# A change to a kernel

A Trainium2 kernel in Tile. Each change is traced through the code before it is run; then its result is given, and at the end why.

## The inputs

From the reference program:

~~~python
D_MODEL = 1024
BATCH = 1
SEQ = 512
DEPTH = 2
N_MIXERS = 2
N_CONV = (DEPTH + 1) // 2
N_ATTN = DEPTH // 2
CONV_WIDTH = 31
N_HEADS = 8
HEAD_DIM = D_MODEL // (2 * N_HEADS)
V_DIM = 2 * HEAD_DIM
Q_BLOCK = 128
NUM_BUCKETS = 32
MAX_EXACT = NUM_BUCKETS // 2
MAX_DISTANCE = 128
D_FF = int(math.ceil(8 * D_MODEL / 3 / 256) * 256)
PLE_DIM = 256
EPS = 1e-6
CHUNK = 64
A_HEADS = 8
A_HEAD_DIM = 64
A_WIDTH = A_HEADS * A_HEAD_DIM
IDX_HEADS = 8
IDX_DIM = 64
TOPK_MAX = 256
B_WIDTH = 512
B_GROUPS = 8
SHORT_CONV = 3
C_WIDTH = 512
POOL_WINDOWS = (2, 4, 8, 16)
C_GROUPS = len(POOL_WINDOWS)
C_GROUP_DIM = C_WIDTH // C_GROUPS
D_HEADS = 8
D_NOPE = 64
D_ROPE = 32
D_V = 64
Q_LORA = 384
KV_LORA = 256
ROPE_BASE = 10000.0
D_FF_2 = 2816
FFN_CONV = 3
LN_EPS = 1e-5
RMS_EPS = 1e-6
DN_ALPHA = (2 * DEPTH) ** 0.25
DN_BETA = (8 * DEPTH) ** -0.25
NEG = -1e30
EVEN_IN = sum(EVEN_SIZES)
EVEN_OUT = A_WIDTH + B_WIDTH
ODD_SIZES = (C_WIDTH, Q_LORA, KV_LORA, D_ROPE)
N_ODD = DEPTH // 2
def setup_inputs(seed=0):
    out = dict(first_inputs(seed))
    for name, value in second_inputs(seed + 1).items():
        if name != "x":
            out[name + "_2"] = value
    return out
def setup_inputs(seed=0):
    import zlib
    import numpy as np
    out = dict(_drawn_inputs(seed))
    spreads = {}
    factors = {'attn_lambda_k2': 2.992,
     'ple_norm_g': 3.713,
     'ada_b_2': 3.18,
     'ln_mix_g_2': 3.728,
     'ln_mix_b_2': 3.979,
     'ln_ffn_g_2': 3.982,
     'ln_ffn_b_2': 4.013,
     'q_norm_g_2': 8.0,
     'w_uq_2': 4.317,
     'kv_norm_g_2': 8.0}
    for name, (base, spread) in spreads.items():
        noise = np.random.default_rng([zlib.crc32(name.encode()), seed]).standard_normal(out[name].shape)
        drawn = base * np.exp(spread * noise) if base else spread * noise
        out[name] = __import__('jax').numpy.asarray(drawn.astype(out[name].dtype))
    for name, factor in factors.items():
        out[name] = (out[name] * factor).astype(out[name].dtype)
    return out
~~~

## The kernel

This version passes the check below. Parts that the changes do not touch are left out, as marked.

~~~python
# ... lines 1 to 4 stand in the diff
import concourse.bass as bass
import concourse.tile as tile
from concourse import mybir
F32 = mybir.dt.float32
F32R = mybir.dt.float32r
AF = mybir.ActivationFunctionType
OP = mybir.AluOpType
AX = mybir.AxisListType
P = 128
T = 512
NT = T // P
D = 1024
KD = D // P
# ... lines 18 to 20 left out
EPS = 1e-6
LN_EPS = 1e-5
NEG = -1e30
GONE = -3e38
ALPHA = 4.0 ** 0.25
LAMBDA_INIT = 0.8 - 0.6 * math.exp(-0.3)
# ... lines 27 to 32 stand in the diff
def _taps(w):
    k, n = w.shape
    return np.asarray(w).reshape(k, n // P, P).transpose(2, 1, 0).reshape(P, -1)
def _t5_bucket(n):
# ... lines 37 to 46 left out
def _wide(w, width, pair):
    w = np.asarray(w)
    k, n = w.shape
    g = k // P // pair
    return np.ascontiguousarray(w.reshape(g, pair, P, n // width, width).transpose(3, 0, 2, 1, 4))
def pack(I):
    f = {k: np.asarray(v) for k, v in I.items()}
# ... lines 54 to 61 stand in the diff
        A[f"gu{l}"] = np.ascontiguousarray(gu.reshape(2 * KF, P, KD, P))
        A[f"down{l}"] = _chunks(f["ffn_w_down"][l])
        A[f"pg{l}"] = _chunks(f["ple_w_gate"][l])
        A[f"pp{l}"] = _chunks(f["ple_w_proj"][l])
# ... lines 66 to 82 left out
    uq = f["w_uq_2"][0].reshape(384, 8, 96)
    uq = np.concatenate([uq, uq[:, :, 80:96], uq[:, :, 64:80]], 2).reshape(384, 1024)
# ... lines 85 to 97 left out
        ("dw", _taps(f["conv_dw_w"][0])), ("dwb", _cols(f["conv_dw_b"])),
# ... lines 99 to 111 left out
    at = 0
# ... lines 113 to 119 left out
    rb = f["rel_bias"].T[:, bucket[np.maximum(dist, 0)]]
# ... lines 121 to 123 left out
    inv = (np.float32(10000.0) ** (-np.arange(0, 32, 2, dtype=np.float32) / np.float32(32))).astype(np.float32)
    ang = (pos[None] * inv[:, None]).astype(np.float32)
    cs = np.zeros((P, T), np.float32)
    cs[64:96] = np.concatenate([np.cos(ang)] * 2, 0)
    cs[96:128] = np.concatenate([-np.sin(ang), np.sin(ang)], 0)
# ... lines 129 to 135 stand in the diff
    wp = ctx.enter_context(tc.tile_pool(name="wp", bufs=3))
    sm = ctx.enter_context(tc.tile_pool(name="sm", bufs=4))
    up = ctx.enter_context(tc.tile_pool(name="up", bufs=2 * KD))
    tp_ = ctx.enter_context(tc.tile_pool(name="tmps", bufs=7))
    ps = ctx.enter_context(tc.tile_pool(name="ps", bufs=1, space=bass.MemoryType.PSUM))
    def mm_bank():
        return ps.tile([P, T], F32, name="mm", bufs=3)
    def lg_bank():
        return ps.tile([P, T], F32, name="lg", bufs=2)
    def tp_bank():
        return ps.tile([P, T], F32, name="tp", bufs=2)
# ... lines 147 to 174 stand in the diff
        return lambda: pl.tile([P, T], F32R, name=name, bufs=bufs)
    def scope(name):
        return tc.tile_pool(name=name, bufs=1)
    def tmp():
        return tp_.tile([P, T], F32, name="tmp")
    def small(n):
        return sm.tile([P, n], F32, name=f"small{n}")
# ... lines 182 to 186 left out
    def pc(name, i=0):
        o = PAR[name] + i
        return par[:, o:o + 1]
# ... lines 190 to 196 left out
    def split(raw, shape, hname, lname):
        wh = wp.tile(shape, F32R, name=hname)
        act.activation(wh, raw, AF.Copy)
        wl = wp.tile(shape, F32R, name=lname)
# ... lines 201 to 209 stand in the diff
        pe.matmul(bank, wl, xh, start=False, stop=stop)
    def gemm(src, kc, xs):
        wh, wl = weight(src, kc)
# ... lines 213 to 219 stand in the diff
        banks = [mm_bank() for _ in range(NT // per)]
        parts = [banks[i // per][:, i % per * width:(i % per + 1) * width] for i in range(NT)]
        pieces, _, pair = src.shape[:3]
        for g in range(pieces):
            wh, wl = weight(src[g], pair, width)
            for a in range(pair):
                k = pair * g + a
                for i in range(NT):
                    s = slice(i * P, i * P + P)
                    first = k == 0 and i % per == 0
                    last = k == pair * pieces - 1 and i % per == per - 1
                    skip = per > 1
# ... lines 232 to 238 stand in the diff
        k = 0
        for kc in FSUB:
            wh, wl = weight(src[:, k:k + kc], kc)
            for a in range(kc):
                mm3(bank, wh[:, a], wl[:, a], xs[k + a][0], xs[k + a][1], k + a == 0, k + a == KF - 1)
# ... lines 244 to 246 left out
    class Sum:
        def __init__(self):
            self.t = None
            self.first = None
        def add(self, t):
            if self.first is None:
                self.first = t
            elif self.t is None:
                self.t = tp_.tile([P, T], F32, name="acc", bufs=2)
                dve.tensor_add(self.t, self.first, t)
            else:
                dve.tensor_add(self.t, self.t, t)
        def get(self):
            return self.first if self.t is None else self.t
    def square(src, total):
        q = tmp()
        act.activation(q, src, AF.Square)
        total.add(q)
    def rstd_cols(total, n, eps):
        bank = st_bank()
        t = total.get()
        for i in range(NT):
            pe.matmul(bank[:, i:i + 1], t[:, i * P:(i + 1) * P], ones[:, 0:1], start=True, stop=True)
        v = small(4)
        dve.tensor_scalar(v, bank[:, 0:NT], 1.0 / n, eps, op0=OP.mult, op1=OP.add)
        r = small(4)
        pool.tensor_tensor(r, v, half[:, 0:4], op=OP.pow)
        return r
    def spread(r):
        bank = st_bank()
        for i in range(NT):
            pe.matmul(bank[:, i * P:(i + 1) * P], r[:, i:i + 1].to_broadcast([P, P]), ident, start=True, stop=True)
        b = tp_.tile([P, T], F32, name="bc", bufs=2)
        act.activation(b, bank, AF.Copy)
        return b
    def scaled_pair(src, g, slot):
        hi, lo = slot(), slot()
        act.activation(hi, src, AF.Copy, scale=g)
        dve.scalar_tensor_tensor(lo, src, g, hi.bitcast(F32), op0=OP.mult, op1=OP.subtract)
        return hi, lo
    def pair(src, slot):
        hi, lo = slot(), slot()
        act.activation(hi, src, AF.Copy)
        dve.tensor_sub(lo, src, hi.bitcast(F32))
        return hi, lo
    def rms_inputs(gname, base=0):
        xs = [scaled_pair(h[:, c], pc(gname, base + c), uslot) for c in range(KD)]
        return xs
    def finish():
        for c in range(KD):
            sp.dma_start(out[:, c], h[:, c])
# ... lines 298 to 304 left out
    def ada(cond, n):
        for _ in range(n):
# ... lines 307 to 310 left out
            raw = wp.tile([P, D], F32, name="raw")
            sp.dma_start(raw, A["ada"][j])
            dve.scalar_tensor_tensor(raw, raw, 1.0, cond, op0=OP.mult, op1=OP.mult, accum_out=mod[:, j:j + 1])
    total = Sum()
    for c in range(KD):
        square(h[:, c], total)
    xs = rms_inputs("conv_g")
    rb = spread(rstd_cols(total, D, EPS))
    scp = ExitStack()
# ... lines 320 to 356 stand in the diff
        mb = tp_.tile([P, T], F32, name="bc", bufs=2)
        act.activation(mb, bank, AF.Copy)
        sq = Sum()
        for z in zs:
# ... lines 361 to 381 stand in the diff
        fp = scp.enter_context(scope("ffn"))
        cond = condition(fp)
        fs = []
        for c in range(KF):
            pg = gemm(A[f"gu{l}"][2 * c], KD, xs)
# ... lines 387 to 395 left out
        total = Sum()
# ... lines 397 to 402 left out
    def ple(l, total):
        xs = rms_inputs("ple_g", l * KD)
        rb = spread(rstd_cols(total, D, EPS))
        total = Sum()
        for c in range(KD):
# ... lines 408 to 411 left out
            dve.tensor_mul(g, bank, rb)
            act.activation(g, g, AF.Sigmoid)
            pool.tensor_mul(g, g, pp)
            dve.tensor_add(h[:, c], h[:, c], g)
            if l == 0:
# ... lines 417 to 427 stand in the diff
            pe.transpose(bank[:, i * P:(i + 1) * P], src(i), ident)
        return bank
    def halves(c):
        return slice(64 * c, 64 * c + 64), slice(64 - 64 * c, 128 - 64 * c)
    def q_stacks(bank, g, slot):
        out = []
        for c in range(2):
            a, b = halves(c)
            q = slot()
            ga = g if isinstance(g, float) else g[a]
            act.activation(q[a], bank[a], AF.Copy, scale=ga)
            dve.scalar_tensor_tensor(q[b], bank[a], ga, q[a].bitcast(F32), op0=OP.mult, op1=OP.subtract)
            out.append(q)
        return out
    def k_stacks(bank, g, slot):
        out = []
        for c in range(2):
            a, b = halves(c)
            hi, lo = slot(), slot()
            ga = g if isinstance(g, float) else g[a]
            for o in (a, b):
                act.activation(hi[o], bank[a], AF.Copy, scale=ga)
            for o in (a, b):
                dve.scalar_tensor_tensor(lo[o], bank[a], ga, hi[a].bitcast(F32), op0=OP.mult, op1=OP.subtract)
            out.append((hi, lo))
        return out
    def logits(q, k, i):
        w = P * (i + 1)
        bank = lg_bank()
        qi = q[:, i * P:(i + 1) * P]
        pe.matmul(bank[:, :w], qi, k[0][:, :w], start=True, stop=False)
        pe.matmul(bank[:, :w], qi, k[1][:, :w], start=False, stop=True)
        return bank
    class Weights:
        def __init__(self, pl, bufs=2):
            self.t = [[pl.tile([P, 2, n], F32R, name=f"wt{x}{n}", bufs=bufs) for n in (T, T // 2)] for x in range(2)]
        def part(self, x, j):
            return self.t[x][j // 2][:, j % 2, (j % 2) * P:]
        def put(self, i, w):
            bank = tp_bank()
            for j in range(i + 1):
                pe.transpose(bank[:, j * P:(j + 1) * P], w[:, j * P:(j + 1) * P], ident)
            b = bank.rearrange("p (j q) -> p j q", q=P)
            for g in range(i // 2 + 1):
                n = min(i + 1 - 2 * g, 2)
                s = slice((i - 2 * g) * P, (i - 2 * g + 1) * P)
                hi, lo = (self.t[x][g][:, 0:n, s] for x in range(2))
                act.activation(hi, b[:, 2 * g:2 * g + n], AF.Copy)
                dve.tensor_sub(lo, b[:, 2 * g:2 * g + n], hi.bitcast(F32))
        def values(self, vh, vl, a):
            bank = po_bank()
            s = slice(a * P, (a + 1) * P)
            for j in range(NT):
                o = bank[:, j * P:]
                pe.matmul(o, vh[:, j, s], self.part(0, j), start=j == 0, stop=False)
                pe.matmul(o, vh[:, j, s], self.part(1, j), start=False, stop=False)
                pe.matmul(o, vl[:, j, s], self.part(0, j), start=False, stop=j == NT - 1)
            return bank
    def v_tiles(pl, src, xs, rc=None, bufs=2):
        vh = pl.tile([P, NT, 256], F32R, name="vh", bufs=bufs)
        vl = pl.tile([P, NT, 256], F32R, name="vl", bufs=bufs)
# ... lines 489 to 497 left out
    def gemm_late(src, xs, k0, take):
        for lo, hi in ((0, k0), (k0, KD)):
            for c in range(KD):
                take(gemm(src[c][:, lo:hi], hi - lo, xs[lo:hi]), c, hi == KD)
            drain()
            yield
    xs = rms_inputs("attn_g")
# ... lines 505 to 515 left out
    gq = cst.tile([P, 2], F32, name="gq")
    dve.tensor_scalar(gq[:, 0:1], pc("qg"), 64.0 ** -0.5, None, op0=OP.mult)
    dve.tensor_scalar(gq[:, 1:2], pc("subg"), 1.0 - LAMBDA_INIT, None, op0=OP.mult)
    at = scp.enter_context(scope("attn"))
    def diff_qk(g):
        t = at.tile([P, NT, 8, 64], F32, name="qk", bufs=2)
        for b in range(2):
            for i, part in enumerate(gemm_wide(A["qkv"][4 * b + g], xs, 256)):
                x, q = t[:, i, 4 * b:4 * b + 4], tmp()
                act.activation(x, part.rearrange("p (c d) -> p c d", d=64), AF.Copy, scale=rc[:, i:i + 1])
                act.activation(q[:, :256], part, AF.Square, scale=rc[:, i:i + 1])
                ss, r = small(4), small(4)
                dve.tensor_reduce(ss, q[:, :256].rearrange("p (c d) -> p c d", d=64), axis=AX.X, op=OP.add)
                dve.tensor_scalar(ss, ss, 1.0 / 64, EPS, op0=OP.mult, op1=OP.add)
# ... lines 530 to 549 stand in the diff
                dve.tensor_scalar(mx[:, c:c + 1], mx[:, c:c + 1], -1.0, None, op0=OP.mult)
                act.activation(e[:, :w], e[:, :w], AF.Exp, bias=mx[:, c:c + 1], accum_out=sums[:, c:c + 1])
                es.append(e)
            r = small(2)
# ... lines 554 to 595 stand in the diff
    gam = cst.tile([P, 2, 2, 2, KD], F32, name="gam")
    mods = cst.tile([P, 2, 2, KD], F32, name="mods")
    def mcol(l, j, c, plus=False):
# ... lines 599 to 610 left out
    after = {(0, 0): (0, 3), (0, 1): (1, 0), (1, 0): (1, 3)}
# ... lines 612 to 619 left out
        dve.tensor_scalar(u, src, scale, shift, op0=OP.mult, op1=OP.add)
        return pair(u, uslot)
    xs = []
# ... lines 623 to 628 left out
    def post_norm(l, a, total):
        sq = center([h[:, c] for c in range(KD)], total)
        rb = spread(rstd_cols(sq, D, LN_EPS))
        xs = []
        for c in range(KD):
            dve.tensor_mul(h[:, c], h[:, c], rb)
            if (l, a) in after:
                xs.append(modulated(h[:, c], nxt[:, l, a, 0, c:c + 1], nxt[:, l, a, 1, c:c + 1]))
                pool.tensor_scalar(h[:, c], h[:, c], gam[:, l, a, 0, c:c + 1], gam[:, l, a, 1, c:c + 1],
                                   op0=OP.mult, op1=OP.add)
            else:
# ... lines 640 to 649 stand in the diff
        def conv3(bank, c):
            w = [par[:, fc + c * 3 + k:fc + c * 3 + k + 1] for k in range(3)]
            t = tmp()
            act.activation(t, bank, AF.Copy, scale=w[2])
            dve.scalar_tensor_tensor(t[:, 1:], bank[:, :T - 1], w[1], t[:, 1:], op0=OP.mult, op1=OP.add)
# ... lines 655 to 657 left out
        for c in range(KF):
# ... lines 659 to 662 left out
            fs.append(pair(v, slots(fp, "f", 2 * KF)))
        total = Sum()
        for c in range(KD):
# ... lines 666 to 677 stand in the diff
        dve.tensor_sub(lo[a], bank[a], hi[a].bitcast(F32))
    at = scp.enter_context(scope("dsa"))
    adist = at.tile([P, T], F32, name="adist")
    sp.dma_start(adist, A["adist"])
    wi = at.tile([P, NT, 8], F32, name="wi")
    masks = [at.tile([P, P * (i + 1)], F32, name=f"mask{i}") for i in range(NT)]
    ix_ = ExitStack()
    ix = ix_.enter_context(scope("index"))
    a, b = halves(0)
    bank = gemm(A["evqi"][4], KD, xs)
    kis = pair(bank, slots(ix, "kis", 2))
    qis = []
    for a in range(4):
        qis += q_stacks(gemm(A["evqi"][a], KD, xs), 1.0, slots(ix, "qis", 8))
    raw = wp.tile([P, KD, 8], F32, name="raw")
    sp.dma_start(raw, A["evwi"])
    wh, wl = split(raw, [P, KD, 8], "whi", "wlo")
    bank = mm_bank()
    for i in range(NT):
        s = slice(i * P, i * P + P)
        o = bank[:, i * 8:(i + 1) * 8]
        for k in range(KD):
            pe.matmul(o, xs[k][0][:, s], wh[:, k], start=k == 0, stop=False)
# ... lines 701 to 732 stand in the diff
        w = [pc("evc", 3 * c + k) for k in range(3)]
        t, y = tmp(), tmp()
        act.activation(t, cg, AF.Copy)
        dve.tensor_mul(t, t, xb)
        act.activation(y, t, AF.Copy, scale=w[2])
        dve.scalar_tensor_tensor(y[:, 1:], t[:, :T - 1], w[1], y[:, 1:], op0=OP.mult, op1=OP.add)
        dve.scalar_tensor_tensor(y[:, 2:], t[:, :T - 2], w[0], y[:, 2:], op0=OP.mult, op1=OP.add)
        dve.tensor_mul(y, y, bg)
        ys["b", c] = pair(y, slots(at, "yb", 8))
# ... lines 742 to 790 stand in the diff
            yk.append(ys["a", 3])
# ... lines 792 to 802 stand in the diff
    cos, sin = rope[64:96], rope[96:128]
    scale = 96.0 ** -0.5
    def latent(n, base, gname):
        sq = Sum()
# ... lines 807 to 812 left out
    kvl, rkv = latent(2, 3, "kvng")
    rkvb = spread(rkv)
    ql, rq = latent(3, 0, "qng")
    rqb = at.tile([P, T], F32, name="rqb")
    dve.tensor_copy(rqb, spread(rq))
    KB = [(at.tile([96, T], F32R, name=f"kbh{b}"), at.tile([96, T], F32R, name=f"kbl{b}")) for b in range(2)]
# ... lines 819 to 823 left out
    t = tmp()
    act.activation(t, gemm(A["odl"][5], KD, xs), AF.Copy)
    rotated(t)
    for kh, kl in KB:
# ... lines 828 to 869 stand in the diff
        sp.dma_start(raw, A["poolw"])
        act.activation(pw[0], raw, AF.Copy)
        dve.tensor_sub(pw[1], raw, pw[0].bitcast(F32))
    def pooled(g):
        bank = gemm(A["odc"][g], KD, xs)
# ... lines 875 to 886 left out
        sh, sl = pair(s0, slots(at, "pool", 2))
        bank = mm_bank()
        mm3(bank, pw[0][:, g], pw[1][:, g], sh, sl, True, True)
# ... lines 890 to 922 stand in the diff
    aps = {}
    for name, a in arrays.items():
# ... lines 925 to 931 stand in the diff
    nc, arrays = build(inputs)
    r = run_bass_kernel_spmd(nc, [arrays], core_ids=[0])
    o = np.asarray(r.results[0]["out"])
    return np.ascontiguousarray(o.transpose(2, 1, 0).reshape(1, T, D))
~~~

## The check

Each version is built for the chip and then run in the instruction-level simulator with its race detector on. The run must end, and the outputs must be finite and agree with the reference within bounds. A version can fail by a data race, a semaphore race, a deadlock, NaN or inf, wrong values, a read of memory that it has not written, or a refusal by the build. The simulator fills memory that was never written with NaN and refuses most reads of bytes that still belong to an earlier tile. Tile gives a tile its slot at its first write; tiles of one tag take their slots in the order in which the code first writes them, while other ready work may be reordered; a deadlock over slots is found when the kernel is built. The race detector takes semaphore waits and drains, with what follows from them, as order. Queue order serves between TensorE's matmuls and transposes, except in the row-tile case below; on another engine it does not order a compute instruction's write after an earlier compute instruction's read, whatever the distance. It also counts as data races, when nothing orders them, two engines on one PSUM bank and 32-partition quadrant, reads included; two matmuls from different row tiles of one tiling mode into one bank and quadrant; and two Pool instructions in which different Q7 cores both read or both write the same 16 partitions, the cores being counted from each operand's start partition. A wait on an engine's compute instruction covers its earlier compute instructions. Most reads of SBUF or PSUM bytes last written under another tensor's name are refused, padding included.

## Change 1, to the kernel above

~~~diff
--- before.py
+++ after.py
@@ -1,4 +1,4 @@
-import collections
+import heapq
 import math
 from contextlib import ExitStack
 import numpy as np
@@ -27,6 +27,11 @@
 TAPS = 31
 WINDOWS = (2, 4, 8, 16)
 FSUB = (8, 7, 7)
+LAG = (2, 2, 2)
+CONV_PE = (0,0,0,0,0,2,3,3)
+CONV_POOL = (12,12,12,12,12,10,6,4)
+WOFF = 50
+CONV_RATE = (2.4, 1.8)
 PAR = {}
 def _cols(v):
     return np.asarray(v).reshape(-1, P).T
@@ -54,8 +59,16 @@
     A = {}
     A["x"] = np.ascontiguousarray(f["x"][0].T.reshape(KD, P, T).transpose(1, 0, 2))
     A["p"] = np.ascontiguousarray(f["p"][:, 0].transpose(0, 2, 1).reshape(2, 2, P, T).transpose(0, 2, 1, 3))
-    ag = np.stack([np.arange(8) * P, np.arange(8) * P + D], 1).reshape(-1, 1) + np.arange(P)[None]
+    ag = np.stack([np.arange(8) * P + D, np.arange(8) * P], 1).reshape(-1, 1) + np.arange(P)[None]
     A["pw1"] = _chunks(f["conv_w_pw1"][0], ag.reshape(-1))
+    dw = f["conv_dw_w"][0]
+    for c in range(KD):
+        n = 8 * CONV_PE[c]
+        if n:
+            dg = np.zeros((n // 8, P, 8, P), np.float32)
+            for k in range(n):
+                dg[k // 8, np.arange(P), k % 8, np.arange(P)] = dw[k, c * P:(c + 1) * P]
+            A[f"dwd{c}"] = dg
     A["pw2"] = _chunks(f["conv_w_pw2"][0])
     for l in range(2):
         gu = np.stack([_chunks(f["ffn_w_gate"][l]), _chunks(f["ffn_w_up"][l])], 1)
@@ -129,7 +142,7 @@
     A["rope"] = cs
     A["icnt"] = np.stack([1.0 / np.minimum(pos + 1, w) for w in WINDOWS]).astype(np.float32)
     return A
-def emit(ctx, tc, A, out, stop=None):
+def emit(ctx, tc, A, out):
     nc = tc.nc
     pe, dve, act, pool, sp = nc.tensor, nc.vector, nc.scalar, nc.gpsimd, nc.sync
     cst = ctx.enter_context(tc.tile_pool(name="cst", bufs=1))
@@ -147,28 +160,25 @@
     def po_bank():
         return ps.tile([P, T], F32, name="po", bufs=1)
     st_bank = tp_bank
-    side = collections.deque()
-    pace = [0.0, 0.0, False]
-    def step():
-        pace[2] = True
-        while side:
-            try:
-                next(side[0])
-                break
-            except StopIteration:
-                side.popleft()
-        pace[2] = False
+    side = []
+    clock = [0, 0, False]
+    def later(t, f, *a):
+        heapq.heappush(side, (t, clock[1], f, a))
+        clock[1] += 1
+    def run_due():
+        clock[2] = True
+        while side and side[0][0] <= clock[0]:
+            _, _, f, a = heapq.heappop(side)
+            f(*a)
+        clock[2] = False
     def pump():
-        if pace[2]:
-            return
-        pace[1] += pace[0]
-        while pace[1] >= 1.0 and side:
-            step()
-            pace[1] -= 1.0
-        pace[1] = min(pace[1], 1.0)
+        if not clock[2]:
+            clock[0] += 1
+            run_due()
     def drain():
         while side:
-            step()
+            clock[0] = max(clock[0], side[0][0])
+            run_due()
     def uslot():
         return up.tile([P, T], F32R, name="u")
     def slots(pl, name, bufs):
@@ -201,9 +211,10 @@
         dve.tensor_sub(wl, raw, wh.bitcast(F32))
         return wh, wl
     def weight(src, kc, n=P):
-        raw = wp.tile([P, kc, n], F32, name="raw")
-        sp.dma_start(raw, src)
-        return split(raw, [P, kc, n], "whi", "wlo")
+        with tc.high_priority(offset=WOFF):
+            raw = wp.tile([P, kc, n], F32, name="raw")
+            sp.dma_start(raw, src)
+            return split(raw, [P, kc, n], "whi", "wlo")
     def mm3(bank, wh, wl, xh, xl, start, stop):
         pe.matmul(bank, wh, xh, start=start, stop=False)
         pe.matmul(bank, wh, xl, start=False, stop=False)
@@ -213,7 +224,8 @@
         bank = mm_bank()
         for k in range(kc):
             mm3(bank, wh[:, k], wl[:, k], xs[k][0], xs[k][1], k == 0, k == kc - 1)
-        pump()
+            if k % 4 == 3 or k == kc - 1:
+                pump()
         return bank
     def gemm_wide(src, xs, width=T):
         per = T // width
@@ -232,7 +244,8 @@
                     pe.matmul(parts[i], xs[k][0][:, s], wh[:, a], start=first, stop=False, skip_group_check=skip)
                     pe.matmul(parts[i], xs[k][1][:, s], wh[:, a], start=False, stop=False, skip_group_check=skip)
                     pe.matmul(parts[i], xs[k][0][:, s], wl[:, a], start=False, stop=last, skip_group_check=skip)
-            pump()
+                if a % 2:
+                    pump()
         return parts
     def gemm_down(src, xs):
         bank = mm_bank()
@@ -320,37 +333,86 @@
     sc = scp.enter_context(scope("conv"))
     zs = []
     total = Sum()
+    lane = [0.0, 0.0]
+    def queue(which, f, *a):
+        lane[which] = max(lane[which], clock[0] + 1) + 1.0 / CONV_RATE[which]
+        later(lane[which], f, *a)
+    def tap_dve(z, a, c, k):
+        s = TAPS - 1 - k
+        dve.scalar_tensor_tensor(z[:, s:], a[:, :T - s], pc("dw", c * TAPS + k), z[:, s:], op0=OP.mult, op1=OP.add)
+    def tap_pool(y, a, c, k):
+        s = TAPS - 1 - k
+        p = sc.tile([P, T], F32, name="prod", bufs=8)
+        act.activation(p[:, :T - s], a[:, :T - s], AF.Copy, scale=pc("dw", c * TAPS + k))
+        pool.tensor_add(y[:, s:], y[:, s:], p[:, :T - s])
+    def tap_first(y, a, c, k):
+        s = TAPS - 1 - k
+        if s:
+            pool.memset(y[:, :s], 0.0)
+        act.activation(y[:, s:], a[:, :T - s], AF.Copy, scale=pc("dw", c * TAPS + k))
+    def tap_pe(c, hi, lo):
+        bank = mm_bank()
+        n = 8 * CONV_PE[c]
+        for g in range(CONV_PE[c]):
+            wh, wl = weight(A[f"dwd{c}"][g], 8)
+            for k in range(8):
+                o = 8 * g + k
+                mm3(bank, wh[:, k], wl[:, k], hi[:, o:o + T], lo[:, o:o + T], o == 0, o == n - 1)
+                if k % 4 == 3:
+                    pump()
+        return bank
+    on_pe = []
     for c in range(KD):
-        pa = gemm(A["pw1"][2 * c], KD, xs)
-        pg = gemm(A["pw1"][2 * c + 1], KD, xs)
+        pg = gemm(A["pw1"][2 * c], KD, xs)
         g = tmp()
         dve.tensor_mul(g, pg, rb)
         act.activation(g, g, AF.Sigmoid, bias=pc("b1", 8 + c))
-        a = tmp()
+        pa = gemm(A["pw1"][2 * c + 1], KD, xs)
+        a = sc.tile([P, T], F32, name="a", bufs=5)
         dve.tensor_mul(a, pa, rb)
         dve.scalar_tensor_tensor(a, a, pc("b1", c), g, op0=OP.add, op1=OP.mult)
         z = sc.tile([P, T], F32, name="z", bufs=KD)
+        zs.append(z)
+        k0, k1 = 8 * CONV_PE[c], 8 * CONV_PE[c] + CONV_POOL[c]
+        if k0:
+            hi, lo = (sc.tile([P, T + TAPS - 1], F32R, name=f"pad{x}", bufs=3) for x in range(2))
+            for x in (hi, lo):
+                pool.memset(x[:, :TAPS - 1].bitcast(F32), 0.0)
+            act.activation(hi[:, TAPS - 1:], a, AF.Copy)
+            dve.tensor_sub(lo[:, TAPS - 1:], a, hi[:, TAPS - 1:].bitcast(F32))
+            on_pe.append((c, hi, lo))
+        y = None
+        if k1 > k0:
+            y = sc.tile([P, T], F32, name="y", bufs=4)
+            queue(1, tap_first, y, a, c, k0)
+            for k in range(k0 + 1, k1):
+                queue(1, tap_pool, y, a, c, k)
         act.activation(z, a, AF.Identity, bias=pc("dwb", c), scale=pc("dw", c * TAPS + TAPS - 1))
-        for k in range(TAPS - 1):
-            s = TAPS - 1 - k
-            dve.scalar_tensor_tensor(z[:, s:], a[:, :T - s], pc("dw", c * TAPS + k), z[:, s:],
-                                     op0=OP.mult, op1=OP.add)
-        zs.append(z)
-        total.add(z)
+        for k in range(k1, TAPS - 1):
+            queue(0, tap_dve, z, a, c, k)
+        def merge(z, y):
+            dve.tensor_add(z, z, y)
+        if y is not None:
+            later(max(lane), merge, z, y)
+        if not k0:
+            later(max(lane) + 0.1, total.add, z)
+    banks = [(c, tap_pe(c, hi, lo)) for c, hi, lo in on_pe]
+    drain()
+    for c, bank in banks:
+        dve.tensor_add(zs[c], zs[c], bank)
+        total.add(zs[c])
     ppd = [nc.dram_tensor(f"ppd{l}", [KD, P, T], F32).ap() for l in range(2)]
     def ple_proj(l):
         ph = []
         for k in range(2):
             raw = tmp()
             sp.dma_start(raw, A["p"][l][:, k])
-            ph.append(pair(raw, slots(sc, "p", 8)))
+            ph.append(pair(raw, slots(sc, "p", 4)))
         for c in range(KD):
             bank = gemm(A[f"pp{l}"][c], 2, ph)
             t = tmp()
             act.activation(t, bank, AF.Copy)
             sp.dma_start(ppd[l][c], t)
-    ple_proj(0)
-    ple_proj(1)
     def center(zs, total):
         bank = st_bank()
         pe.matmul(bank, means, total.get(), start=True, stop=True)
@@ -361,21 +423,21 @@
             dve.tensor_sub(z, z, mb)
             square(z, sq)
         return sq
+    ple_proj(0)
     sq = center(zs, total)
     rb = spread(rstd_cols(sq, D, EPS))
     xs = []
     for c, z in enumerate(zs):
         dve.tensor_mul(z, z, rb)
         act.activation(z, z, AF.Silu, bias=pc("clb", c), scale=pc("clg", c))
-        xs.append(pair(z, slots(sc, "y", 2 * KD)))
+        xs.append(pair(z, uslot))
+    ple_proj(1)
     total = Sum()
     for c in range(KD):
         bank = gemm(A["pw2"][c], KD, xs)
         dve.scalar_tensor_tensor(h[:, c], bank, pc("b2", c), h[:, c], op0=OP.add, op1=OP.add)
         square(h[:, c], total)
     scp.close()
-    if stop == "mix0":
-        return finish()
     def swiglu(l, total):
         xs = rms_inputs("ffn_g", l * KD)
         rb = spread(rstd_cols(total, D, EPS))
@@ -417,11 +479,7 @@
                 square(h[:, c], total)
         return total
     total = swiglu(0, total)
-    if stop == "ffn0":
-        return finish()
     total = ple(0, total)
-    if stop == "ple0":
-        return finish()
     def flipped(src):
         bank = tp_bank()
         for i in range(NT):
@@ -530,20 +588,20 @@
                 pool.tensor_tensor(r, ss, half[:, 0:4], op=OP.pow)
                 dve.tensor_mul(x, x, r[:, :, None].to_broadcast([P, 4, 64]))
         return t
-    def diff_head(head, qk, vh, vl):
+    def diff_head(t0, head, qk, vh, vl):
         s = head % 2
         strip = at.tile([P, T], F32, name="strip", bufs=2)
         sp.dma_start(strip, A["bias"][head])
-        qs = q_stacks(flipped(lambda i: qk[:, i, 2 * s:2 * s + 2]), gq[:, 0:1], slots(at, "qs", 4))
-        ks = k_stacks(flipped(lambda i: qk[:, i, 4 + 2 * s:6 + 2 * s]), pc("kg"), slots(at, "ks", 6))
-        yield
-        wt = Weights(at)
-        for i in range(NT):
+        d = {}
+        def stacks():
+            d["q"] = q_stacks(flipped(lambda i: qk[:, i, 2 * s:2 * s + 2]), gq[:, 0:1], slots(at, "qs", 4))
+            d["k"] = k_stacks(flipped(lambda i: qk[:, i, 4 + 2 * s:6 + 2 * s]), pc("kg"), slots(at, "ks", 6))
+        def softmax(i):
             w = P * (i + 1)
             es = []
             sums, mx = small(2), small(2)
             for c in range(2):
-                bank = logits(qs[c], ks[c], i)
+                bank = logits(d["q"][c], d["k"][c], i)
                 e = tmp()
                 dve.tensor_tensor_reduce(out=e[:, :w], in0=bank[:, :w], in1=strip[:, T - w:], scale=1.0, scalar=-3e38,
                                          op0=OP.add, op1=OP.max, accum_out=mx[:, c:c + 1])
@@ -554,42 +612,50 @@
             dve.reciprocal(r, sums)
             dve.tensor_scalar(es[1][:, :w], es[1][:, :w], r[:, 1:2], neglam, op0=OP.mult, op1=OP.mult)
             dve.scalar_tensor_tensor(es[0][:, :w], es[0][:, :w], r[:, 0:1], es[1][:, :w], op0=OP.mult, op1=OP.add)
-            wt.put(i, es[0])
-            yield
-        bank = wt.values(vh, vl, s)
-        sq = Sum()
-        square(bank, sq)
-        rb = spread(rstd_cols(sq, P, EPS))
-        o = at.tile([P, T], F32, name="of", bufs=7)
-        dve.scalar_tensor_tensor(o, bank, gq[:, 1:2], rb, op0=OP.mult, op1=OP.mult)
-        of.append(o)
-        yield
+            d["e", i] = es[0]
+        def turn(i):
+            if i == 0:
+                d["wt"] = Weights(at)
+            d["wt"].put(i, d["e", i])
+        def values():
+            d["o"] = d["wt"].values(vh, vl, s)
+            d["sq"] = Sum()
+            square(d["o"], d["sq"])
+        def stat():
+            d["r"] = rstd_cols(d["sq"], P, EPS)
+        def out():
+            rb = spread(d["r"])
+            o = at.tile([P, T], F32, name="of", bufs=7)
+            dve.scalar_tensor_tensor(o, d["o"], gq[:, 1:2], rb, op0=OP.mult, op1=OP.mult)
+            of.append(o)
+        later(t0, stacks)
+        for i in range(NT):
+            later(t0 + LAG[0] + i, softmax, i)
+            later(t0 + LAG[0] + LAG[1] + i, turn, i)
+        t1 = t0 + LAG[0] + LAG[1] + 3
+        later(t1 + LAG[2], values)
+        later(t1 + LAG[2] + 1, stat)
+        later(t1 + LAG[2] + 2, out)
     of = []
-    pace[0] = 2.0
     for g in range(4):
         qk = diff_qk(g)
         vh, vl = v_tiles(at, A["qkv"][8 + g], xs, rc)
-        drain()
+        if g == 3:
+            while len(of) < 6:
+                pump()
         for s in range(2):
-            side.append(diff_head(2 * g + s, qk, vh, vl))
+            diff_head(clock[0] + 1 + 6 * s, 2 * g + s, qk, vh, vl)
     os = [pair(o, uslot) for o in of]
     total = Sum()
     def take(bank, c, last):
         dve.tensor_add(h[:, c], h[:, c], bank)
         if last:
             square(h[:, c], total)
-    pace[0] = 1.5
     for _ in gemm_late(A["wo"], os, 6, take):
         os += [pair(o, uslot) for o in of[6:]] if len(os) == 6 else []
     scp.close()
-    if stop == "mix1":
-        return finish()
     total = swiglu(1, total)
-    if stop == "ffn1":
-        return finish()
     ple(1, total)
-    if stop == "ple1":
-        return finish()
     modp = cst.tile([P, 96], F32, name="modp")
     dve.tensor_add(mod, mod, par[:, PAR["adab"]:PAR["adab"] + 96])
     dve.tensor_scalar(modp, mod, 1.0, None, op0=OP.add)
@@ -640,10 +706,6 @@
                 g, b = (("mixg", "mixb"), ("lfg", "lfb"))[a]
                 dve.tensor_scalar(h[:, c], h[:, c], pc(g, l * KD + c), pc(b, l * KD + c), op0=OP.mult, op1=OP.add)
         return xs
-    def plain(l, a):
-        for c in range(KD):
-            dve.tensor_scalar(h[:, c], h[:, c], 1.0 / ALPHA, None, op0=OP.mult)
-        finish()
     def conv_ffn(l, xs):
         fp = scp.enter_context(scope("ffn"))
         fc = PAR[f"fc{l}"]
@@ -666,12 +728,17 @@
             residual(gemm_down(A[f"dn{l}"][c], fs), c, mcol(l, 5, c, True), total)
         scp.close()
         return post_norm(l, 1, total)
-    def soft_weights(wt, i, e, w, src, bias, scale=1.0):
+    def soft_weights(e, w, src, bias, scale=1.0):
         s, r = small(1), small(1)
         act.activation(e[:, :w], src, AF.Exp, bias=bias, scale=scale, accum_out=s)
         dve.reciprocal(r, s)
         dve.tensor_scalar(e[:, :w], e[:, :w], r, None, op0=OP.mult)
-        wt.put(i, e)
+        return e
+    def head_times(t0, softmax, turn, values):
+        for i in range(NT):
+            later(t0 + i, softmax, i)
+            later(t0 + LAG[1] + i, turn, i)
+        later(t0 + LAG[1] + 3 + LAG[2], values)
     def half_pair(bank, s, hi, lo):
         a = halves(s)[0]
         act.activation(hi[a], bank[a], AF.Copy)
@@ -701,32 +768,36 @@
             pe.matmul(o, xs[k][1][:, s], wh[:, k], start=False, stop=False)
             pe.matmul(o, xs[k][0][:, s], wl[:, k], start=False, stop=k == KD - 1)
     act.activation(wi.rearrange("p a b -> p (a b)"), bank[:, :32], AF.Copy, scale=8.0 ** -0.5 * 64.0 ** -0.5)
-    def selection():
-        dve.memset(masks[0], 0.0)
-        dve.memset(masks[0][0:64, 64:128], NEG)
-        scores = {}
-        for i in (1, 2, 3):
-            w = P * (i + 1)
-            sc = scores[i] = ix.tile([P, T], F32, name="score", bufs=3)
-            for hd in range(8):
-                bank = logits(qis[hd], kis, i)
-                r = tmp()
-                act.activation(r[:, :w], bank[:, :w], AF.Relu)
-                if hd:
-                    dve.scalar_tensor_tensor(sc[:, :w], r[:, :w], wi[:, i, hd:hd + 1], sc[:, :w],
-                                             op0=OP.mult, op1=OP.add)
-                else:
-                    dve.tensor_scalar(sc[:, :w], r[:, :w], wi[:, i, 0:1], None, op0=OP.mult)
-                yield
+    scores = {}
+    def score(i, hd):
+        w = P * (i + 1)
+        if hd == 0:
+            scores[i] = ix.tile([P, T], F32, name="score", bufs=3)
+        sc = scores[i]
+        bank = logits(qis[hd], kis, i)
+        r = tmp()
+        act.activation(r[:, :w], bank[:, :w], AF.Relu)
+        if hd:
+            dve.scalar_tensor_tensor(sc[:, :w], r[:, :w], wi[:, i, hd:hd + 1], sc[:, :w], op0=OP.mult, op1=OP.add)
+        else:
+            dve.tensor_scalar(sc[:, :w], r[:, :w], wi[:, i, 0:1], None, op0=OP.mult)
+        if hd == 7:
             dve.memset(sc[0:64, w - 64:w], NEG)
-        for i in (1, 2, 3):
-            w, sc = P * (i + 1), scores[i]
-            for _ in range(16):
-                top = small(8)
-                dve.max(out=top, in_=sc[:, :w])
-                dve.match_replace(out=sc[:, :w], in_to_replace=top, in_values=sc[:, :w], imm_value=GONE)
-                yield
+    def best(i, n):
+        w, sc = P * (i + 1), scores[i]
+        top = small(8)
+        dve.max(out=top, in_=sc[:, :w])
+        dve.match_replace(out=sc[:, :w], in_to_replace=top, in_values=sc[:, :w], imm_value=GONE)
+        if n == 15:
             dve.tensor_scalar(masks[i], sc[:, :w], -2e38, NEG, op0=OP.is_gt, op1=OP.mult)
+    dve.memset(masks[0], 0.0)
+    dve.memset(masks[0][0:64, 64:128], NEG)
+    t0 = clock[0] + 1
+    for i in (1, 2, 3):
+        for hd in range(8):
+            later(t0 + (8 * i - 8 + hd) // 4, score, i, hd)
+        for n in range(16):
+            later(t0 + 2 * i + (16 * i - 16 + n) // 3, best, i, n)
     ys = {}
     def short_conv(c):
         bg, cg, xb = (gemm(A["evb"][4 * a + c], KD, xs) for a in range(3))
@@ -742,49 +813,54 @@
     def dsa_qk(a):
         qs = q_stacks(gemm(A["evqk"][a], KD, xs), 0.125, slots(dp, "qs", 4))
         return qs, k_stacks(gemm(A["evqk"][4 + a], KD, xs), 1.0, slots(dp, "ks", 6))
-    def dsa_heads(a, qs, ks, vh, vl):
-        y = (at.tile([P, T], F32R, name="ya", bufs=6), at.tile([P, T], F32R, name="ya", bufs=6)) \
-            if a < 3 else (uslot(), uslot())
-        for s in range(2):
-            wt = Weights(dp)
-            for i in range(NT):
-                w = P * (i + 1)
-                e, mx = tmp(), small(1)
-                dve.scalar_tensor_tensor(e[:, :w], adist[:, T - w:], -(2.0 ** -(2 * a + s + 1)), masks[i],
-                                         op0=OP.mult, op1=OP.add)
-                bank = logits(qs[s], ks[s], i)
-                dve.tensor_tensor_reduce(out=e[:, :w], in0=bank[:, :w], in1=e[:, :w], scale=1.0, scalar=-3e38,
-                                         op0=OP.add, op1=OP.max, accum_out=mx)
-                dve.tensor_scalar(mx, mx, -1.0, None, op0=OP.mult)
-                soft_weights(wt, i, e, w, e[:, :w], mx)
-                yield
-            half_pair(wt.values(vh, vl, a % 2), s, *y)
-            yield
-        ys["a", a] = y
-    side.append(selection())
-    pace[0] = 8.0
+    ya = {}
+    def dsa_head(t0, a, s, qs, ks, vh, vl):
+        d = {}
+        def softmax(i):
+            w = P * (i + 1)
+            e, mx = tmp(), small(1)
+            dve.scalar_tensor_tensor(e[:, :w], adist[:, T - w:], -(2.0 ** -(2 * a + s + 1)), masks[i],
+                                     op0=OP.mult, op1=OP.add)
+            bank = logits(qs[s], ks[s], i)
+            dve.tensor_tensor_reduce(out=e[:, :w], in0=bank[:, :w], in1=e[:, :w], scale=1.0, scalar=-3e38,
+                                     op0=OP.add, op1=OP.max, accum_out=mx)
+            dve.tensor_scalar(mx, mx, -1.0, None, op0=OP.mult)
+            d[i] = soft_weights(e, w, e[:, :w], mx)
+        def turn(i):
+            if i == 0:
+                d["wt"] = Weights(dp)
+            d["wt"].put(i, d[i])
+        def values():
+            if s == 0:
+                ya[a] = (at.tile([P, T], F32R, name="ya", bufs=6), at.tile([P, T], F32R, name="ya", bufs=6)) \
+                    if a < 3 else (uslot(), uslot())
+            half_pair(d["wt"].values(vh, vl, a % 2), s, *ya[a])
+            if s == 1:
+                ys["a", a] = ya[a]
+        head_times(t0, softmax, turn, values)
     short_conv(0)
     short_conv(1)
     drain()
     ix_.close()
     dp_ = ExitStack()
     dp = dp_.enter_context(scope("dsattn"))
-    pace[0] = 2.0
     for a in range(4):
         if a % 2 == 0:
             v = v_tiles(dp, A["evv"][a // 2], xs)
         qk = dsa_qk(a)
         if a in (1, 3):
             short_conv(2 + a // 2)
-        drain()
-        side.append(dsa_heads(a, *qk, *v))
+        if a == 3:
+            while len(ys) < 7:
+                pump()
+        for s in range(2):
+            dsa_head(clock[0] + 2 + 4 * s, a, s, *qk, *v)
     total = Sum()
     def take(bank, c, last):
         if last:
             residual(bank, c, mcol(0, 2, c, True), total)
         else:
             dve.scalar_tensor_tensor(h[:, c], bank, mcol(0, 2, c, True), h[:, c], op0=OP.mult, op1=OP.add)
-    pace[0] = 1.5
     yk = [ys["b", c] for c in range(4)] + [ys["a", a] for a in range(3)]
     for _ in gemm_late(A["evo"], yk, 7, take):
         if len(yk) == 7:
@@ -792,11 +868,7 @@
     dp_.close()
     scp.close()
     xs = post_norm(0, 0, total)
-    if stop == "smix0":
-        return plain(0, 0)
     xs = conv_ffn(0, xs)
-    if stop == "sffn0":
-        return plain(0, 1)
     at = scp.enter_context(scope("mla"))
     rope = at.tile([P, T], F32, name="rope")
     sp.dma_start(rope, A["rope"])
@@ -828,42 +900,51 @@
         act.activation(kh[64:96], t[64:96], AF.Copy)
         dve.tensor_sub(kl[64:96], t[64:96], kh[64:96].bitcast(F32))
     ys = {}
-    def mla_heads(a, vh, vl):
-        kb = gemm(A["uk"][a], 2, kvl)
-        kn = at.tile([P, T], F32, name="kn", bufs=1)
-        dve.tensor_mul(kn, kb, rkvb)
-        y = (at.tile([P, T], F32R, name="yd", bufs=4), at.tile([P, T], F32R, name="yd", bufs=4)) \
-            if a < 2 else (uslot(), uslot())
-        for s in range(2):
-            head = 2 * a + s
+    def mla_pair(t0, a, vh, vl):
+        d = {}
+        def keys():
+            d["kn"] = at.tile([P, T], F32, name="kn", bufs=1)
+            dve.tensor_mul(d["kn"], gemm(A["uk"][a], 2, kvl), rkvb)
+        def query(s):
             kh, kl = KB[s]
+            kn = d["kn"]
             act.activation(kh[0:64], kn[64 * s:64 * s + 64], AF.Copy)
             dve.tensor_sub(kl[0:64], kn[64 * s:64 * s + 64], kh[0:64].bitcast(F32))
-            qb = gemm(A["uq"][head], 3, ql)
             t = tmp()
-            dve.tensor_mul(t, qb, rqb)
+            dve.tensor_mul(t, gemm(A["uq"][2 * a + s], 3, ql), rqb)
             rotated(t)
             qh, qlo = at.tile([96, T], F32R, name="qh", bufs=2), at.tile([96, T], F32R, name="ql", bufs=2)
             act.activation(qh, t[0:96], AF.Copy)
             dve.tensor_sub(qlo, t[0:96], qh.bitcast(F32))
-            yield
-            wt = Weights(at, 1)
-            for i in range(NT):
-                w = P * (i + 1)
-                q = slice(i * P, (i + 1) * P)
-                bank = lg_bank()
-                pe.matmul(bank[:, :w], qh[:, q], kh[:, :w], start=True, stop=False)
-                pe.matmul(bank[:, :w], qh[:, q], kl[:, :w], start=False, stop=False)
-                pe.matmul(bank[:, :w], qlo[:, q], kh[:, :w], start=False, stop=True)
-                dve.memset(bank[0:64, w - 64:w], NEG)
-                mx = small(1)
-                dve.tensor_reduce(mx, bank[:, :w], axis=AX.X, op=OP.max)
-                dve.tensor_scalar(mx, mx, -scale, None, op0=OP.mult)
-                soft_weights(wt, i, tmp(), w, bank[:, :w], mx, scale)
-                yield
-            half_pair(wt.values(vh, vl, a % 2), s, *y)
-            yield
-        ys["d", a] = y
+            d["q", s] = qh, qlo
+        def softmax(s, i):
+            kh, kl = KB[s]
+            qh, qlo = d["q", s]
+            w = P * (i + 1)
+            q = slice(i * P, (i + 1) * P)
+            bank = lg_bank()
+            pe.matmul(bank[:, :w], qh[:, q], kh[:, :w], start=True, stop=False)
+            pe.matmul(bank[:, :w], qh[:, q], kl[:, :w], start=False, stop=False)
+            pe.matmul(bank[:, :w], qlo[:, q], kh[:, :w], start=False, stop=True)
+            dve.memset(bank[0:64, w - 64:w], NEG)
+            mx = small(1)
+            dve.tensor_reduce(mx, bank[:, :w], axis=AX.X, op=OP.max)
+            dve.tensor_scalar(mx, mx, -scale, None, op0=OP.mult)
+            d[s, i] = soft_weights(tmp(), w, bank[:, :w], mx, scale)
+        def turn(s, i):
+            if i == 0:
+                d["wt", s] = Weights(at, 1)
+            d["wt", s].put(i, d[s, i])
+        def values(s):
+            if s == 0:
+                ys["d", a] = (at.tile([P, T], F32R, name="yd", bufs=4), at.tile([P, T], F32R, name="yd", bufs=4)) \
+                    if a < 2 else (uslot(), uslot())
+            half_pair(d["wt", s].values(vh, vl, a % 2), s, *ys["d", a])
+        later(t0, keys)
+        for s in range(2):
+            t = t0 + 1 + 6 * s
+            later(t, query, s)
+            head_times(t + 2, lambda i, s=s: softmax(s, i), lambda i, s=s: turn(s, i), lambda s=s: values(s))
     pw = at.tile([P, 4, P], F32R, name="pwh"), at.tile([P, 4, P], F32R, name="pwl")
     def pool_weights():
         raw = wp.tile([P, 4, P], F32, name="raw")
@@ -890,33 +971,29 @@
         ys["c", g] = scaled_pair(bank, pc("pscale", g), slots(at, "yc", 4) if g < 2 else uslot)
     pool_weights()
     v = v_tiles(at, A["uv"][0], kvl, rkv, 1)
-    side.append(mla_heads(0, *v))
-    side.append(mla_heads(1, *v))
-    pace[0] = 6.0
+    mla_pair(clock[0] + 1, 0, *v)
+    mla_pair(clock[0] + 13, 1, *v)
     for g in range(4):
         pooled(g)
     drain()
     v = v_tiles(at, A["uv"][1], kvl, rkv, 1)
-    side.append(mla_heads(2, *v))
-    side.append(mla_heads(3, *v))
+    mla_pair(clock[0] + 1, 2, *v)
+    mla_pair(clock[0] + 13, 3, *v)
     total = Sum()
     def take(bank, c, last):
         if last:
             residual(bank, c, mcol(1, 2, c, True), total)
         else:
             dve.scalar_tensor_tensor(h[:, c], bank, mcol(1, 2, c, True), h[:, c], op0=OP.mult, op1=OP.add)
-    pace[0] = 3.0
     yk = [ys["c", g] for g in range(4)] + [ys["d", a] for a in range(2)]
     for _ in gemm_late(A["odo"], yk, 6, take):
         if len(yk) == 6:
             yk += [ys["d", a] for a in (2, 3)]
     scp.close()
     xs = post_norm(1, 0, total)
-    if stop == "smix1":
-        return plain(1, 0)
     conv_ffn(1, xs)
     return finish()
-def build(I, stop=None):
+def build(I):
     import concourse.bacc as bacc
     nc = bacc.Bacc("TRN2", target_bir_lowering=False, num_devices=1)
     arrays = pack(I)
@@ -925,7 +1002,7 @@
         aps[name] = nc.dram_tensor(f"in_{name}", a.shape, F32, kind="ExternalInput").ap()
     out = nc.dram_tensor("out", [P, KD, T], F32, kind="ExternalOutput").ap()
     with tile.TileContext(nc) as tc, ExitStack() as ctx:
-        emit(ctx, tc, aps, out, stop)
+        emit(ctx, tc, aps, out)
     return nc, {f"in_{k}": v for k, v in arrays.items()}
 def kernel(**inputs):
     from concourse.bass_utils import run_bass_kernel_spmd
~~~

### Trace

1. The diff, in order.
   - Constants and `pack`: `LAG`, `CONV_PE`, `CONV_POOL`; the `pw1` halves are swapped; diagonal matrices `dwd5..7`.
   - `side` becomes a heap on a clock. `weight` gets `high_priority`. `gemm` and `gemm_wide` pump inside their k loops.
   - Conv: taps split over DVE, ACT plus Pool, and PE. Tags `a` 5, `y` 4, `prod` 8, `pad0`/`pad1` 3, `p` 4. The post-norm pairs move to `u`.
   - Differential attention, DSA scores and heads, and MLA become timed tasks. The `stop` exits go.

2. Data of the conv. `ag` now puts gate columns (`+ D`) first, and `pg` reads `pw1[2*c]`, so the halves match. For c=5, n=16 gives `dwd5` shape (2,128,8,128); `[g]` fits raw `[P, 8, P]`. `hi` has 542 columns with 30 in front. Tap o reads `hi[:, o:o+512]`, which is a[t-(30-o)], the same shift as `s = TAPS-1-k`. Largest o is 23, end 535, inside 542. Columns 0..29 come from `pool.memset`, 30..541 from ACT or DVE, all under the tile's name. Every tap is covered once: c=0 Pool 0..11, DVE 12..29; c=5 PE 0..15, Pool 16..25, DVE 26..29; c=6 PE 0..23, Pool 24..29; c=7 PE 0..23, Pool 24..27, DVE 28,29. Tap 30 is the Identity activation.

3. Is any of `y` unwritten? `tap_first` zeroes `y[:, :s]` (s=30 for c=0, 14 for c=5) and ACT writes the rest. Later taps have smaller s. `merge` therefore reads 512 written columns. `prod` is read only over `:T-s`, just as written. Operands of Pool are SBUF only, all from partition 0.

4. Do `a` and `y` run out of slots? Two gemms give four ticks per c. Lane 0 after c=0: 5+18/2.4=12.5, then 20, 27.5, 35, 42.5. Lane 1: 11.7, 18.3, 25, 31.7, 38.3. `a` of c=5 is first written at clock 24, and the taps of c=0 are issued by 12.5. For c=6: 28 against 20. For c=7: 32 against 27.5. The fifth `y` starts near 32.2, after merge 0 at 12.5; the eighth near 47.7, after merge 3 at 35. No code-order inversion exists.

5. Does merge precede a tap of its channel? `later(max(lane), merge)` has the same time as the last tap but a larger counter, so it pops later. `total.add` is 0.1 later still. The unique counter also keeps functions from being compared. For PE channels, `drain()` empties the heap before the bank is added and before `total.add`.

6. PSUM: `tap_pe` holds three `mm` banks at once, of three. Tasks popped there are taps, merges and sums, none with a bank. The adds release all three before `ple_proj(0)` takes one. Each add has one PSUM input, legal for VectorE.

7. Space: conv now has z 16, a 10, prod 16, pads about 13, y 8, p 8, about 71 KiB, against 64 before. The `ffn` scope alone holds 44 `f` tiles of 2 KiB, 88 KiB, so conv does not set the peak. `u` needs 16 for the new pairs, after the `pw1` gemms free theirs.

8. Differential heads. `stacks` t0, softmax t0+2..5, turn t0+4..7, values t0+9, stat +10, out +11; the next head is at least six later. The `qkv` gemms give four ticks each, 12 per g as far as printed, so heads stay at least six apart. `po` is held +9..+11, next use +15. Weights live +4..+9, with two buffers. `turn(i-2)` has the smaller counter than `softmax(i)`, so about three `tmp` slots are live of seven. At g=3 the pump loop ends with six outputs; the eighth `of` needs one of the seven slots, and `os` has already read `of[0]`.

9. Index scores. i=1 at t0, t0+1; best from t0+2. i=2 scored by t0+3, best from t0+9; i=3 by t0+5, best from t0+16. `memset` NEG runs at hd 7, before any `best` of the same i. `drain()` comes before `ix_.close()`.

10. DSA `ks` has six buffers, four tiles per a. Heads of a=0 start at C+2; softmax(3) of s=0 is at C+5. `k_stacks` for a=1 is written at C+4, two tiles in fresh slots and two needing head 0's. Does this lock? The last reader, `logits` of softmax(3), comes later in the code. It needs an `lg` bank, a `tmp`, `small` tiles and existing `qs`/`ks`; `k_stacks` takes no `lg` bank, `tmp` or `small` tile, and `short_conv`'s `tmp` tiles follow its gemms. Nothing in softmax(3) waits on the blocked copy, so the scheduler can place it first and free the slots. The same at a=3 (22 against 23).

11. The loop `while len(ys) < 7` gets four `b` entries and a=0,1,2, so it ends. Weights live T+2..T+7, with heads at least four apart, so two buffers suffice. `ya` is six tiles.

12. MLA tasks call `gemm` inside another gemm. Outer bank plus at most keys and query, which fall on separate ticks, is three `mm` banks; nested gemms do not pump since `clock[2]` is set. Pooled(2) writes to `u` while `xs` holds 16, so its bank waits for pooled(3)'s reads; query(1) at tick 8 is the third bank and comes when those matmuls are issued. Weights(at, 1): values at t0+10, next turn t0+11; then t0+16 against t0+17. `kn` is last read at t0+7 and rewritten at t0+12. `KB[0]` is last read at t0+6 and rewritten at t0+13. Lines 875 to 886 are left out.

13. `high_priority` moves weight loads up, but `raw`, `whi`, `wlo` keep their tag order, and a slot is freed by earlier ACT and DVE reads (`raw`) or earlier matmuls (`whi`, `wlo`). Those do not need the later weights.

14. Is the `bitcast(F32)` memset into an F32R tile legal? Bytes are zero, which any rounding preserves; the Trainium skill does not say whether a build check objects. No printed line refuses it.

15. No printed line leads to a failure. The riskiest access is the `ks` reuse in DSA, closed by softmax(3)'s independence of the blocked `k_stacks`; next is the three-bank hold in `tap_pe`, closed by bank-free tasks. The forecast is a pass, with residual risk of a slot deadlock.

Verdict before the run: it passes the check (chance of passing: 77 in 100).

### Result

The version passed the check.

## Why change 1 passed

A near version read memory that it had not written, or went out of bounds:

~~~text
RuntimeError: Attempt to read data for sbuf tensor ya_12974 (id: 2046) accessed memory that's potentially conflicting with
  - f_9353 (line 173, 
~~~

From that version to this one (the hunks that bear on the fault; 16 others are left out):

~~~diff
--- before.py
+++ after.py
@@ -766,4 +814,5 @@
         qs = q_stacks(gemm(A["evqk"][a], KD, xs), 0.125, slots(dp, "qs", 4))
         return qs, k_stacks(gemm(A["evqk"][4 + a], KD, xs), 1.0, slots(dp, "ks", 6))
+    ya = {}
     def dsa_head(t0, a, s, qs, ks, vh, vl):
         d = {}
@@ -784,7 +833,9 @@
         def values():
             if s == 0:
-                ys["a", a] = (at.tile([P, T], F32R, name="ya", bufs=6), at.tile([P, T], F32R, name="ya", bufs=6)) \
+                ya[a] = (at.tile([P, T], F32R, name="ya", bufs=6), at.tile([P, T], F32R, name="ya", bufs=6)) \
                     if a < 3 else (uslot(), uslot())
-            half_pair(d["wt"].values(vh, vl, a % 2), s, *ys["a", a])
+            half_pair(d["wt"].values(vh, vl, a % 2), s, *ya[a])
+            if s == 1:
+                ys["a", a] = ya[a]
         head_times(t0, softmax, turn, values)
     short_conv(0)
~~~

The easiest place to break is the hand-over of `ya` tiles from the timed heads to `gemm_late`. Each pair is filled in two steps: `half_pair(..., s, *ya[a])` writes 64 partitions for s=0 and the other 64 for s=1, four ticks later. The gate `while len(ys) < 7: pump()` only counts keys. In this version `if s == 1: ys["a", a] = ya[a]` makes the key appear after both halves are issued, so seven entries mean four `b` pairs and three full `a` pairs.

The near version set `ys["a", a]` at s=0. The gate could then be satisfied with the second half of a=2 still in the heap. `gemm_late(A["evo"], yk, 7, take)` reads all seven pairs in its first gemm, and only one pump (at k=3) comes before k=6. The reading matmul thus preceded the second `half_pair` in code order, and Tile had no write to make it wait for. Half the tile still held bytes of an `f` tile from the earlier ffn scope. The message names exactly `ya_12974` against `f_9353`; that the tile is a=2's is likely, not named.

The rule, from the task's check and the message: most reads of bytes last written under another tensor's name are refused. Pair a=3 is safe because `drain()` runs before `yk` takes it. MLA still registers `ys["d", a]` at s=0, but a `drain()` stands before each use.

On a chip. No chip run of this version is shown, and a pass in the simulator leaves that open.

The trace in hindsight. The outcome was forecast correctly, but no step reached the deciding point. Step 11 looked at the right loop and asked only whether "it ends", not whether both halves of each counted pair were written; step 15 then ranked `ks` reuse as the riskiest access. The recounted clock values hold, among them 22 against 23 in step 10 and t0+16 against t0+17 in step 12.

Step 8's ticks per wide gemm and step 10's 22 depend on left-out piece sizes; step 12 leaves out part of `pooled`. The pass settles the `ks` reuse, the three-bank holds and the builder's acceptance of the bitcast memset in step 14, for the simulator and build.

To carry over. When a change splits a tile's writes over deferred tasks and gates its reader on a count of dictionary entries, check that the entry is made only after the last partial write is issued, or that a full drain precedes the read.
